# Two-layer trunk: dilated attention, gated recurrence, layer norms and squared-ReLU FFNs

A Trainium2 kernel in Tile, and a series of changes to it. Each change is traced through the code, then its result is given.

The kernel runs one dilated-attention layer and one gated-recurrence layer, each followed by `outproj_ln` and `ffn`, with activations kept transposed and split into hi and lo F32R parts so that three matmuls stand for one fp32 product. While TensorE projects one unit or head, closures in the list `fill` (`pend` inside `hgrn`) run the previous unit's attention or recurrence steps between the projections, with ScalarE and VectorE evacuating PSUM banks. Nearly all [P, 1024] tiles share tag "u" with NSLOT = 30 slots, and PSUM is divided among the tags mm (3 banks), s (2), pt (2) and o (1). `outproj_ln` projects six of eight row blocks for six row tiles while the last `fill` and `tail` finish blocks 6 and 7, then a second loop adds those and normalises. Semaphores are generated from the tracked reads and writes of each tile, and a slot passes on once every access to its earlier tile is done.

## The inputs

The reference program's inputs, by name, type and shape:

~~~text
x: float32 [1, 1024, 1024]
attn_w_in: float32 [1, 1024, 9216]
attn_w_out: float32 [1, 1024, 1024]
hgrn_w_in: float32 [1, 1024, 3072]
hgrn_w_out: float32 [1, 1024, 1024]
hgrn_norm_g: float32 [1, 1024]
lb_logits: float32 [2, 1024]
ln_mix_g: float32 [2, 1024]
ln_mix_b: float32 [2, 1024]
ln_ffn_g: float32 [2, 1024]
ln_ffn_b: float32 [2, 1024]
ffn_w_up: float32 [2, 1024, 4096]
ffn_w_down: float32 [2, 4096, 1024]
~~~

## The kernel

This version passes the check below.

~~~python
import math
from contextlib import ExitStack
import concourse.bass as bass
import concourse.tile as tile
from concourse import mybir
from concourse.masks import make_identity
from concourse._compat import with_exitstack
F32 = mybir.dt.float32
F32R = mybir.dt.float32r
U8 = mybir.dt.uint8
AF = mybir.ActivationFunctionType
ALU = mybir.AluOpType
AX = mybir.AxisListType
P = 128
D = 1024
S = 1024
NK = D // P
HD = 64
NPAIR = 8
DIL = (1, 4, 16)
NG = 3
FF = 4096
NFF = FF // P
ALPHA = 4 ** 0.25
LN_EPS = 1e-5
RMS_EPS = 1e-6
CH = 64
NCH = S // CH
NSLOT = 30
@with_exitstack
def trunk_kernel(
    ctx: ExitStack,
    tc: tile.TileContext,
    x: bass.AP,
    xT: bass.AP,
    w_attn: bass.AP,
    w_attn_out: bass.AP,
    w_hgrn: bass.AP,
    w_hgrn_out: bass.AP,
    hgrn_g: bass.AP,
    lb_logits: bass.AP,
    ln_mix_g: bass.AP,
    ln_mix_b: bass.AP,
    ln_ffn_g: bass.AP,
    ln_ffn_b: bass.AP,
    w_up: bass.AP,
    w_down: bass.AP,
    cos_t: bass.AP,
    sin_t: bass.AP,
    masks: bass.AP,
    cmask: bass.AP,
    smask: bass.AP,
    out: bass.AP,
):
    nc = tc.nc
    cp = ctx.enter_context(tc.tile_pool(name="cp", bufs=1))
    xp = ctx.enter_context(tc.tile_pool(name="xp", bufs=1))
    up = ctx.enter_context(tc.tile_pool(name="up", bufs=NSLOT))
    wp = ctx.enter_context(tc.tile_pool(name="wp", bufs=3))
    sp = ctx.enter_context(tc.tile_pool(name="sp", bufs=4))
    ps = ctx.enter_context(tc.tile_pool(name="ps", bufs=1, space=bass.MemoryType.PSUM))
    dp = ctx.enter_context(tc.tile_pool(name="dp", bufs=1, space=bass.MemoryType.DRAM))
    def U(name, dt=F32):
        return up.tile([P, 1024], dt, name=name, tag="u")
    def bank(tag, name):
        return ps.tile([P, 512], F32, name=name, tag=tag, bufs={"mm": 3, "s": 2, "pt": 2, "o": 1}[tag])
    def small(shape, name, bufs=4):
        return sp.tile(shape, F32, name=name, tag=name, bufs=bufs)
    act = nc.scalar.activation
    nc.scalar.preload_act_table_set("natural_log_exp_and_others")
    ident = cp.tile([P, P], F32, name="ident")
    make_identity(nc, ident)
    eps_ln = cp.tile([P, 1], F32, name="eps_ln")
    nc.gpsimd.memset(eps_ln, LN_EPS)
    eps_rms = cp.tile([P, 1], F32, name="eps_rms")
    nc.gpsimd.memset(eps_rms, RMS_EPS)
    one = cp.tile([P, 1], F32, name="one")
    nc.gpsimd.memset(one, 1.0)
    def split(raw, hi, lo):
        act(hi, raw, AF.Copy)
        nc.vector.tensor_sub(lo, raw, hi.bitcast(F32))
    def w_load(ap, name):
        raw = U(name + "r")
        nc.sync.dma_start(raw, ap)
        hi = U(name + "h", F32R)
        lo = U(name + "l", F32R)
        split(raw, hi, lo)
        return hi, lo
    def new_xT(half, name):
        return (xp.tile([P, NK, 512], F32R, name=f"{name}h{half}", tag=f"xh{half}"),
                xp.tile([P, NK, 512], F32R, name=f"{name}l{half}", tag=f"xl{half}"))
    def proj(w, xs):
        wh = w[0].rearrange("p (k c) -> p k c", c=P)
        wl = w[1].rearrange("p (k c) -> p k c", c=P)
        o = bank("mm", "pmm")
        for k in range(NK):
            nc.tensor.matmul(o, wh[:, k], xs[0][:, k], start=k == 0, stop=False)
            nc.tensor.matmul(o, wh[:, k], xs[1][:, k], start=False, stop=False)
            nc.tensor.matmul(o, wl[:, k], xs[0][:, k], start=False, stop=k == NK - 1)
        return o
    def rows(ps_t, a, w, t, dm, ks, start, stop):
        n = len(ks)
        for i, k in enumerate(ks):
            ah, al = a[k]
            wh, wl = w[k]
            c = slice(dm * 512, dm * 512 + 512)
            nc.tensor.matmul(ps_t, ah(t), wh[:, c], start=start and i == 0, stop=False)
            nc.tensor.matmul(ps_t, ah(t), wl[:, c], start=False, stop=False)
            nc.tensor.matmul(ps_t, al(t), wh[:, c], start=False, stop=stop and i == n - 1)
    def bcast_rows(ap, name):
        t = U(name)
        nc.sync.dma_start(t, ap.rearrange("(o d) -> o d", o=1).broadcast_to([P, D]))
        return t
    def ln_math(z, gB, bB):
        st = small([P, 2, 6], "lnst")
        for i in range(2):
            nc.vector.bn_stats(st[:, i], z[:, i * 512:(i + 1) * 512])
        mv = small([P, 2], "lnmv")
        nc.vector.bn_aggr(mv, st)
        w = small([P, 4], "lnw")
        act(w[:, 0:1], mv[:, 1:2], AF.Ln, bias=eps_ln)
        act(w[:, 1:2], w[:, 0:1], AF.Exp, scale=-0.5)
        r = w[:, 1:2]
        nc.vector.tensor_scalar(w[:, 2:3], mv[:, 1:2], LN_EPS, r, op0=ALU.add, op1=ALU.mult)
        nc.vector.tensor_scalar(w[:, 2:3], w[:, 2:3], r, -0.5, op0=ALU.mult, op1=ALU.mult)
        nc.vector.tensor_scalar(w[:, 3:4], w[:, 2:3], 1.5, r, op0=ALU.add, op1=ALU.mult)
        nb = small([P, 1], "lnnb")
        nc.vector.tensor_scalar(nb, mv[:, 0:1], w[:, 3:4], -1.0, op0=ALU.mult, op1=ALU.mult)
        act(z, z, AF.Identity, bias=nb, scale=w[:, 3:4])
        nc.vector.tensor_mul(z, z, gB)
        nc.gpsimd.tensor_add(z, z, bB)
    def ln_tr(t, z, xs):
        hi, lo = xs[t // 4]
        c = slice((t % 4) * P, (t % 4) * P + P)
        for j in range(2):
            pt = bank("pt", "lnpt")
            for i in range(4):
                k = j * 4 + i
                nc.tensor.transpose(pt[:, i * P:(i + 1) * P], z[:, k * P:(k + 1) * P], ident)
            pv = pt.rearrange("p (k c) -> p k c", c=P)
            act(hi[:, j * 4:j * 4 + 4, c], pv, AF.Copy)
            nc.vector.tensor_sub(lo[:, j * 4:j * 4 + 4, c], pv, hi[:, j * 4:j * 4 + 4, c].bitcast(F32))
    def attention():
        cosT = U("cosT")
        sinT = U("sinT")
        xs = []
        for h in range(2):
            xs.append(new_xT(h, "x"))
        w0 = []
        for h in range(2):
            for kk in range(4):
                raw = U("xraw")
                nc.sync.dma_start(raw, xT[h, :, kk * 1024:(kk + 1) * 1024])
                split(raw.rearrange("p (k c) -> p k c", c=512), xs[h][0][:, kk * 2:kk * 2 + 2],
                      xs[h][1][:, kk * 2:kk * 2 + 2])
                if h == 0 and kk == 0:
                    w0.append(w_load(w_attn[0], "w"))
        nc.sync.dma_start(cosT, cos_t)
        nc.sync.dma_start(sinT, sin_t)
        mask = cp.tile([P, 384], F32, name="mask")
        nc.sync.dma_start(mask, masks)
        ml = cp.tile([P, 2, NG, 256], F32, name="ml")
        nc.gpsimd.memset(ml, 1.0)
        fdram = dp.tile([2 * NPAIR, NG, S], F32, name="fdram")
        mdram = dp.tile([4, 2, NG * 4, S], F32, name="mdram")
        units = [(qd * 2 + pl, g) for qd in range(4) for pl in range(2) for g in range(NG)]
        blocks = []
        for (pr, g) in units:
            for t in range(3):
                blocks.append((g * 3 + t) * NPAIR + pr)
        loaded = {}
        def prefetch(i):
            if i < len(blocks) and i not in loaded:
                loaded[i] = w0[0] if i == 0 else w_load(w_attn[blocks[i]], "w")
        def cls(tl, g):
            d = DIL[g]
            return tl if d == 1 else tl.rearrange("p (r n) -> p n r", r=d)
        def nat(ap, g):
            d = DIL[g]
            return ap if d == 1 else ap.rearrange("p (n r) -> p n r", r=d)
        def rope(e, g, nm):
            rot = U("rot")
            for b4 in range(4):
                o = (b4 ^ 1) * 32
                nc.sync.dma_start(rot[b4 * 32:b4 * 32 + 32, :], e[o:o + 32, :])
            qT = U(nm)
            nc.vector.tensor_mul(cls(qT, g), nat(e, g), nat(cosT, g))
            nc.gpsimd.tensor_mul(rot, rot, sinT)
            nc.vector.tensor_add(cls(qT, g), cls(qT, g), nat(rot, g))
            return qT
        def pieces(pr, g, qT, kT, vT, og, sS):
            hc = g * 4 + (pr % 2) * 2
            st = {}
            def has_prev(b):
                return (g == 0 and b > 0) or (g == 1 and b % 2 == 1)
            def vtrans():
                vn = U("vn")
                for j in range(2):
                    pt = bank("pt", "vpt")
                    for i in range(4):
                        b = j * 4 + i
                        nc.tensor.transpose(pt[:, i * P:(i + 1) * P], vT[:, b * P:(b + 1) * P], ident)
                    nc.vector.tensor_copy(vn[:, j * 512:(j + 1) * 512], pt)
                st["vn"] = vn
            def qk(b0):
                sb = [bank("s", "s").rearrange("p (b k) -> p b k", b=2) for _ in range(2)]
                for j in range(2):
                    b = b0 + j
                    prev = has_prev(b)
                    n = 256 if prev else 128
                    k0 = (b - 1 if prev else b) * P
                    for h in range(2):
                        nc.tensor.matmul(sb[h][:, j, :n], qT[h * HD:(h + 1) * HD, b * P:(b + 1) * P],
                                         kT[h * HD:(h + 1) * HD, k0:k0 + n], start=True, stop=True,
                                         skip_group_check=True)
                for j in range(2):
                    b = b0 + j
                    prev = has_prev(b)
                    n = 256 if prev else 128
                    m = mask[:, 0:256] if prev else (mask[:, 256:384] if g == 2 else mask[:, 128:256])
                    p = wp.tile([P, 2, 256], F32, name="p", tag="p")
                    for h in range(2):
                        nm = sS[:, 0, hc + h, b:b + 1]
                        nc.vector.tensor_tensor_reduce(p[:, h, :n], sb[h][:, j, :n], m, -0.125, 3.0e38,
                                                       op0=ALU.add, op1=ALU.min, accum_out=nm)
                    for h in range(2):
                        act(p[:, h, :n], p[:, h, :n], AF.Exp, bias=sS[:, 0, hc + h, b:b + 1], scale=-1.0,
                            accum_out=sS[:, 1, hc + h, b:b + 1])
                    st["p", b] = p
            def ptr(b):
                p = st.pop(("p", b))
                nb = 2 if has_prev(b) else 1
                pt = bank("pt", "ppt")
                for h in range(2):
                    for i in range(nb):
                        nc.tensor.transpose(pt[:, (h * nb + i) * P:(h * nb + i + 1) * P],
                                            p[:, h, i * P:(i + 1) * P], ident)
                pts = wp.tile([P, 512], F32, name="pts", tag="pts")
                if b % 2:
                    nc.vector.tensor_copy(pts[:, :2 * nb * P], pt[:, :2 * nb * P])
                else:
                    act(pts[:, :2 * nb * P], pt[:, :2 * nb * P], AF.Copy)
                st["pt", b] = pts
            def pv(b):
                if b % 4 == 0:
                    st["o"] = bank("o", "o")
                o = st["o"]
                pts = st.pop(("pt", b))
                nb = 2 if has_prev(b) else 1
                for i in range(nb):
                    kb = b - nb + 1 + i
                    for h in range(2):
                        nc.tensor.matmul(o[h * HD:(h + 1) * HD, (b % 4) * P:(b % 4 + 1) * P],
                                         st["vn"][:, kb * P + h * HD:kb * P + (h + 1) * HD],
                                         pts[:, (h * nb + i) * P:(h * nb + i + 1) * P],
                                         start=i == 0, stop=i == nb - 1, skip_group_check=True)
                if b % 4 == 3:
                    hb = b // 4
                    d = DIL[g]
                    if d == 1:
                        act(og[:, hb * 512:(hb + 1) * 512], o, AF.Copy)
                    else:
                        r = d // 2
                        act(og.rearrange("p (n r) -> p r n", r=d)[:, hb * r:(hb + 1) * r, :],
                            o.rearrange("p (r n) -> p r n", r=r), AF.Copy)
            return [
                [vtrans, lambda: qk(0)],
                [lambda: ptr(0), lambda: ptr(1), lambda: qk(2)],
                [lambda: pv(0), lambda: pv(1), lambda: ptr(2), lambda: ptr(3), lambda: qk(4)],
                [lambda: pv(2), lambda: pv(3), lambda: ptr(4), lambda: ptr(5), lambda: qk(6)],
                [lambda: pv(4), lambda: pv(5), lambda: ptr(6), lambda: ptr(7)],
                [lambda: pv(6), lambda: pv(7)],
            ]
        def combine_tr(qd, sS):
            pt = bank("pt", "mpt")
            for w in range(2):
                nc.tensor.transpose(pt[:96, w * P:(w + 1) * P], sS[:, w].rearrange("p a b -> p (a b)"), ident)
            sr = wp.tile([96, 256], F32, name="sr", tag="p")
            nc.vector.tensor_copy(sr, pt[:96, 0:256])
            for w in range(2):
                nc.sync.dma_start(mdram[qd, w].rearrange("a (b q) -> (a b) q", q=P), sr[:, w * P:(w + 1) * P])
            for g in range(NG):
                d = DIL[g]
                n = 256 // d
                for w in range(2):
                    for i in range(4):
                        dst = ml[32 * i:32 * i + 4, w, g, :]
                        src = mdram[qd, w, g * 4:g * 4 + 4, :]
                        if d == 1:
                            nc.sync.dma_start(dst, src[:, i * 256:(i + 1) * 256])
                        else:
                            nc.sync.dma_start(dst.rearrange("p (r n) -> p r n", r=d),
                                              src.rearrange("p (r n) -> p r n", r=d)[:, :, i * n:(i + 1) * n])
        def combine(qd, ogs, oN):
            def cv(tl, g):
                d = DIL[g]
                return tl if d == 1 else tl.rearrange("p (r n) -> p n r", r=d)
            m = ml[:, 0]
            l = ml[:, 1]
            v = nc.vector
            mn = wp.tile([P, 256], F32, name="mn", tag="p")
            v.tensor_tensor(nat(mn, 1), nat(m[:, 0], 1), cv(m[:, 1], 1), op=ALU.min)
            v.tensor_tensor(nat(mn, 2), nat(mn, 2), cv(m[:, 2], 2), op=ALU.min)
            for g in range(NG):
                v.tensor_sub(cv(m[:, g], g), nat(mn, g), cv(m[:, g], g))
            act(m, m, AF.Exp)
            v.tensor_mul(l, l, m)
            den = wp.tile([P, 256], F32, name="den", tag="p")
            v.tensor_add(nat(den, 1), nat(l[:, 0], 1), cv(l[:, 1], 1))
            v.tensor_add(nat(den, 2), nat(den, 2), cv(l[:, 2], 2))
            v.reciprocal(den, den)
            for g in range(NG):
                v.tensor_mul(nat(l[:, g], g), cv(m[:, g], g), nat(den, g))
            for q in range(4):
                nc.sync.dma_start(fdram[qd * 4:qd * 4 + 4, :, q * 256:(q + 1) * 256], l[32 * q:32 * q + 4])
            for pl in range(2):
                h0 = qd * 4 + pl * 2
                acc = ogs[pl][0]
                for g in range(NG):
                    fb = U("fb")
                    for h in range(2):
                        nc.sync.dma_start(fb[h * HD:(h + 1) * HD, :],
                                          fdram[h0 + h, g:g + 1, :].broadcast_to([HD, S]))
                    eng = nc.gpsimd if g == 1 else nc.vector
                    eng.tensor_mul(ogs[pl][g], ogs[pl][g], fb)
                nc.vector.tensor_add(acc, acc, ogs[pl][2])
                nc.vector.tensor_add(acc, acc, ogs[pl][1])
                oN.append(acc)
        oN = []
        fill = None
        tail = None
        prefetch(0)
        ui = 0
        for qd in range(4):
            sS = small([P, 2, NG * 4, 8], "stats", 2)
            ogs = [[None] * NG for _ in range(2)]
            for pl in range(2):
                pr = qd * 2 + pl
                for g in range(NG):
                    es = []
                    res = []
                    for t in range(3):
                        bi = ui * 3 + t
                        prefetch(bi + 1)
                        w = loaded[bi]
                        e = U("e" if t < 2 else "vT")
                        for h in range(2):
                            o = proj(w, xs[h])
                            if t < 2:
                                act(e[:, h * 512:(h + 1) * 512], o, AF.Copy)
                            else:
                                d = DIL[g]
                                if d == 1:
                                    act(e[:, h * 512:(h + 1) * 512], o, AF.Copy)
                                else:
                                    n = 512 // d
                                    act(e.rearrange("p (r n) -> p n r", r=d)[:, h * n:(h + 1) * n, :],
                                        o.rearrange("p (n r) -> p n r", r=d), AF.Copy)
                            if fill is not None:
                                for f in fill[t * 2 + h]:
                                    f()
                        res.append(rope(e, g, "qT" if t == 0 else "kT") if t < 2 else e)
                        del loaded[bi]
                    if tail is not None:
                        for f in tail:
                            f()
                        tail = None
                    ogs[pl][g] = U("og")
                    fill = pieces(pr, g, *res, ogs[pl][g], sS)
                    ui += 1
            tail = [lambda qd=qd, sS=sS: combine_tr(qd, sS), lambda qd=qd, ogs=ogs: combine(qd, ogs, oN)]
        return oN, fill, tail
    def outproj_ln(w_dram, oN, fill, tail, resid, gB_ap, bB_ap, name):
        a = {}
        w = {}
        xo = [new_xT(h, name + "o") for h in range(2)]
        def split_k(k, h):
            split(oN[k][:, h * 512:(h + 1) * 512], xo[h][0][:, k], xo[h][1][:, k])
        for k in range(NK):
            a[k] = (lambda t, k=k: xo[t // 4][0][:, k, (t % 4) * P:(t % 4) * P + P],
                    lambda t, k=k: xo[t // 4][1][:, k, (t % 4) * P:(t % 4) * P + P])
        for h in range(2):
            for k in range(6):
                if h == 0:
                    w[k] = w_load(w_dram[k], "wo")
                split_k(k, h)
        z = []
        step = 0
        NA = 6
        for t in range(8):
            zt = U("z")
            nc.sync.dma_start(zt, resid(t))
            z.append(zt)
        for t in range(NA):
            for dm in range(2):
                o = bank("mm", "pmm")
                rows(o, a, w, t, dm, range(6), True, True)
                c = slice(dm * 512, dm * 512 + 512)
                nc.vector.scalar_tensor_tensor(z[t][:, c], z[t][:, c], ALPHA, o, op0=ALU.mult, op1=ALU.add)
                if step < len(fill):
                    for f in fill[step]:
                        f()
                step += 1
                if step == len(fill):
                    for f in tail:
                        f()
                    for k in (6, 7):
                        w[k] = w_load(w_dram[k], "wo")
        for h in range(2):
            for k in (6, 7):
                split_k(k, h)
        gB = bcast_rows(gB_ap, "gB")
        bB = bcast_rows(bB_ap, "bB")
        xn = [None, None]
        def tr(t):
            if xn[t // 4] is None:
                xn[t // 4] = new_xT(t // 4, name + "n")
            ln_tr(t, z[t], xn)
        lag = {5: (0, 1), 6: (2, 3), 7: (4, 5)}
        for t in range(8):
            for dm in range(2):
                o = bank("mm", "pmm")
                c = slice(dm * 512, dm * 512 + 512)
                if t < NA:
                    rows(o, a, w, t, dm, (6, 7), True, True)
                    nc.vector.tensor_add(z[t][:, c], o, z[t][:, c])
                else:
                    rows(o, a, w, t, dm, range(8), True, True)
                    nc.vector.scalar_tensor_tensor(z[t][:, c], z[t][:, c], ALPHA, o, op0=ALU.mult, op1=ALU.add)
            ln_math(z[t], gB, bB)
            for u in lag.get(t, ()):
                tr(u)
        xn[1] = xn[1] or new_xT(1, name + "n")
        return z, xn, [lambda: tr(6), lambda: tr(7)]
    def ffn(li, z, xs, late, gB_ap, bB_ap, last):
        wu, wd, hs = {}, {}, {}
        def pre_up(f):
            if f < NFF and f not in wu:
                wu[f] = w_load(w_up[li, f], "wu")
        def pre_down(f):
            if f < NFF and f not in wd:
                wd[f] = w_load(w_down[li, f], "wd")
        def up_evac(f, h, o):
            if h == 0:
                hs[f] = (U("hh", F32R), U("hl", F32R))
            hh, hl = hs[f]
            c = slice(h * 512, (h + 1) * 512)
            r = wp.tile([P, 512], F32, name="r", tag="p")
            act(r, o, AF.Relu)
            nc.gpsimd.tensor_mul(r, r, r)
            act(hh[:, c], r, AF.Copy)
            nc.vector.tensor_sub(hl[:, c], r, hh[:, c].bitcast(F32))
        def up_pair(f0, by_half):
            order = [(f, h) for h in range(2) for f in (f0, f0 + 1)] if by_half else \
                    [(f, h) for f in (f0, f0 + 1) for h in range(2)]
            for f, h in order:
                pre_up(f)
                pre_up(f + 1)
                up_evac(f, h, proj(wu[f], xs[h]))
                if late:
                    late.pop(0)()
            for f in (f0, f0 + 1):
                del wu[f]
        cnt = [0]
        def down(fs, first, done=None):
            a = {}
            for f in fs:
                hh, hl = hs.pop(f)
                a[f] = (lambda t, hh=hh: hh[:, t * P:(t + 1) * P], lambda t, hl=hl: hl[:, t * P:(t + 1) * P])
            w = {f: wd.pop(f) for f in fs}
            for t in range(8):
                for dm in range(2):
                    o = bank("s" if cnt[0] % 2 else "pt", "pdn")
                    cnt[0] += 1
                    rows(o, a, w, t, dm, fs, True, True)
                    c = slice(dm * 512, dm * 512 + 512)
                    if first:
                        nc.vector.scalar_tensor_tensor(z[t][:, c], z[t][:, c], ALPHA, o, op0=ALU.mult, op1=ALU.add)
                    else:
                        nc.vector.tensor_add(z[t][:, c], o, z[t][:, c])
                if done is not None:
                    done(t)
        gB = bB = None
        xn = [None, None]
        def tr(t):
            if xn[t // 4] is None:
                xn[t // 4] = new_xT(t // 4, f"f{li}n")
            ln_tr(t, z[t], xn)
        def done(t):
            ln_math(z[t], gB, bB)
            if last:
                nc.sync.dma_start(out[t * P:(t + 1) * P, :], z[t])
            else:
                nc.sync.dma_start(x3d[t * P:(t + 1) * P, :], z[t])
                if t >= 2:
                    tr(t - 2)
        up_pair(0, True)
        ng = NFF // 2
        for i in range(ng - 2):
            pre_down(2 * i)
            pre_down(2 * i + 1)
            up_pair(2 * i + 2, False)
            down([2 * i, 2 * i + 1], i == 0)
        for f in range(NFF - 4, NFF):
            pre_down(f)
        gB = bcast_rows(gB_ap, "gB")
        bB = bcast_rows(bB_ap, "bB")
        up_pair(NFF - 2, False)
        down(list(range(NFF - 4, NFF)), False, done)
        return xn, [lambda: tr(6), lambda: tr(7)]
    def hgrn_consts():
        lg = cp.tile([P, 2, 8], F32, name="lg")
        nc.sync.dma_start(lg, lb_logits)
        cc = {}
        def c8(name):
            cc[name] = cp.tile([P, 8], F32, name="hc_" + name)
            return cc[name]
        v = nc.vector
        mx = c8("mx")
        v.tensor_tensor(mx, lg[:, 0], lg[:, 1], op=ALU.max)
        e = cp.tile([P, 2, 8], F32, name="hc_e")
        for i in range(2):
            v.tensor_sub(e[:, i], lg[:, i], mx)
        act(e, e, AF.Exp)
        den = c8("den")
        v.tensor_add(den, e[:, 0], e[:, 1])
        v.reciprocal(den, den)
        for i in range(2):
            v.tensor_mul(e[:, i], e[:, i], den)
        lb = c8("lb")
        v.tensor_add(lb, e[:, 0], e[:, 1])
        v.tensor_sub(lb, lb, e[:, 0])
        oml = c8("oml")
        v.tensor_scalar(oml, lb, -1.0, 1.0, op0=ALU.mult, op1=ALU.add)
        def safe_ln(src, name):
            t = c8(name)
            v.tensor_scalar(t, src, 1e-18, None, op0=ALU.max)
            act(t, t, AF.Ln)
            return t
        def cut(t, src, name):
            m = c8(name)
            v.tensor_scalar(m, src, 0.0, None, op0=ALU.is_gt)
            v.tensor_mul(t, t, m)
            v.tensor_scalar(m, m, -1.0, 1e30, op0=ALU.add, op1=ALU.mult)
            v.tensor_add(t, t, m)
        A = safe_ln(lb, "A")
        cut(A, lb, "Am")
        C = safe_ln(oml, "C")
        dd = c8("dd")
        v.tensor_scalar(dd, oml, -1.0, 1.0, op0=ALU.mult, op1=ALU.add)
        iz = c8("iz")
        v.tensor_scalar(iz, dd, 0.0, None, op0=ALU.is_equal)
        v.tensor_scalar(dd, dd, 1e-30, None, op0=ALU.max)
        v.reciprocal(dd, dd)
        v.tensor_mul(dd, dd, lb)
        v.tensor_mul(C, C, dd)
        v.tensor_mul(iz, iz, lb)
        v.tensor_sub(C, C, iz)
        cut(C, oml, "Cm")
        CA = c8("CA")
        v.tensor_sub(CA, C, A)
        g = cp.tile([P, 8], F32, name="hg")
        nc.sync.dma_start(g, hgrn_g)
        cm = cp.tile([P, 512], U8, name="cm")
        cmf = wp.tile([P, 512], F32, name="cmf", tag="p")
        nc.sync.dma_start(cmf, cmask)
        v.tensor_copy(cm, cmf)
        return A, C, CA, g, cm
    def hgrn(xs, late, consts):
        A, C, CA, gT, cm = consts
        aTt = U("aT")
        nc.gpsimd.memset(aTt, 0.0)
        aTs = [aTt[:, 0:512], aTt[:, 512:1024]]
        sm = U("smask")
        nc.sync.dma_start(sm, smask)
        order = [(hd, t) for hd in range(8) for t in (1, 0, 2)]
        loaded = {}
        def prefetch(i):
            if i < len(order) and i not in loaded:
                hd, t = order[i]
                loaded[i] = w_load(w_hgrn[t * 8 + hd], "w")
        def head_pieces(hd, kd, kd2, qd, vT, dec, oNt):
            st = {}
            def trans(src, name):
                d = U(name)
                for j in range(2):
                    pt = bank("pt", "hpt")
                    for i in range(4):
                        b = j * 4 + i
                        nc.tensor.transpose(pt[:, i * P:(i + 1) * P], src[:, b * P:(b + 1) * P], ident)
                    act(d[:, j * 512:(j + 1) * 512], pt, AF.Copy)
                st[name] = d
            def amat(j):
                s = bank("s", "as")
                for i in range(4):
                    t = j * 4 + i
                    nc.tensor.matmul(s[:, i * P:(i + 1) * P], kd[:, t * P:(t + 1) * P], qd[:, t * P:(t + 1) * P],
                                     start=True, stop=True, skip_group_check=True)
                nc.vector.copy_predicated(aTs[j], cm, s)
            def kv(j):
                if j == 0:
                    st["S"] = [U("stA"), U("stB")]
                kb = [bank("s", "kvps") for _ in range(2)]
                cs = [c for c in range(j * 8, j * 8 + 8) if c < NCH - 1]
                for c in cs:
                    r = slice((c % 2) * CH, (c % 2) * CH + CH)
                    t = c // 2
                    nc.tensor.matmul(kb[c % 2][:, (t % 4) * P:(t % 4 + 1) * P], st["k2n"][r, t * P:(t + 1) * P],
                                     st["vn"][r, t * P:(t + 1) * P], start=True, stop=True, skip_group_check=True)
                for c in cs:
                    dst = state(c + 1)
                    kvc = kb[c % 2][:, (c // 2 % 4) * P:(c // 2 % 4 + 1) * P]
                    if c == 0:
                        nc.vector.tensor_copy(dst, kvc)
                    else:
                        nc.vector.scalar_tensor_tensor(dst, state(c), dec[:, c:c + 1], kvc,
                                                       op0=ALU.mult, op1=ALU.add)
            def state(c):
                return st["S"][c // 8][:, (c % 8) * P:(c % 8 + 1) * P]
            def omat(j):
                o = bank("o", "ho")
                for i in range(4):
                    t = j * 4 + i
                    cs = slice(i * P, (i + 1) * P)
                    nc.tensor.matmul(o[:, cs], aTs[j][:, cs], st["vn"][:, t * P:(t + 1) * P],
                                     start=True, stop=False, skip_group_check=True)
                    for c in (2 * t, 2 * t + 1):
                        if c == 0:
                            continue
                        nc.tensor.matmul(o[(c % 2) * CH:(c % 2) * CH + CH, cs], qd[:, c * CH:(c + 1) * CH],
                                         state(c), start=False, stop=c % 2 == 1, skip_group_check=True)
                sq = wp.tile([P, 512], F32, name="sq", tag="p")
                act(sq, o, AF.Square)
                w = small([P, 4, 4], "rms")
                nc.vector.tensor_reduce(w[:, 0], sq.rearrange("p (t e) -> p t e", e=P), axis=AX.X, op=ALU.add)
                nc.vector.tensor_scalar(w[:, 0], w[:, 0], 1.0 / P, RMS_EPS, op0=ALU.mult, op1=ALU.add)
                act(w[:, 1], w[:, 0], AF.Ln)
                act(w[:, 1], w[:, 1], AF.Exp, scale=-0.5)
                nc.vector.tensor_mul(w[:, 2], w[:, 0], w[:, 1])
                nc.vector.tensor_mul(w[:, 2], w[:, 2], w[:, 1])
                nc.vector.tensor_scalar(w[:, 2], w[:, 2], -0.5, 1.5, op0=ALU.mult, op1=ALU.add)
                nc.vector.tensor_mul(w[:, 3], w[:, 2], w[:, 1])
                on = wp.tile([P, 512], F32, name="on", tag="pts")
                nc.vector.tensor_mul(on.rearrange("p (t e) -> p t e", e=P), o.rearrange("p (t e) -> p t e", e=P),
                                     w[:, 3].unsqueeze(2).broadcast_to([P, 4, P]))
                st["on", j] = on
            def otr(j):
                on = st.pop(("on", j))
                pt = bank("pt", "opt")
                for i in range(4):
                    nc.tensor.transpose(pt[:, i * P:(i + 1) * P], on[:, i * P:(i + 1) * P], ident)
                act(oNt[:, j * 512:(j + 1) * 512], pt, AF.Identity, scale=gT[:, hd:hd + 1])
            return [
                [lambda: trans(vT, "vn"), lambda: trans(kd2, "k2n")],
                [lambda: amat(0), lambda: amat(1)],
                [lambda: kv(0)],
                [lambda: kv(1), lambda: omat(0)],
                [lambda: omat(1)],
                [lambda: otr(0)],
                [lambda: otr(1)],
            ]
        oN = []
        pend = []
        prefetch(0)
        n = 0
        for hd in range(8):
            e = {}
            slots = [(t, h) for t in (1, 0, 2) for h in range(2)]
            if hd == 0:
                slots = [(t, h) for h in range(2) for t in (1, 0, 2)]
                for i in range(3):
                    prefetch(i)
            seen = set()
            cur = {}
            for t, h in slots:
                bi = hd * 3 + (1, 0, 2).index(t)
                prefetch(bi)
                prefetch(bi + 1)
                if t not in e:
                    e[t] = U(("qe", "ze", "vTh")[t])
                o = proj(loaded[bi], xs[h])
                act(e[t][:, h * 512:(h + 1) * 512], o, AF.Copy)
                if pend:
                    for f in pend.pop(0):
                        f()
                if late:
                    late.pop(0)()
                if h == 1 and t == 1:
                    z = e[1]
                    a1 = U("a1")
                    act(a1, z, AF.Abs)
                    act(a1, a1, AF.Exp, scale=-1.0)
                    act(a1, a1, AF.Ln, bias=one)
                    ls = U("ls")
                    nc.vector.scalar_tensor_tensor(ls, z, 0.0, a1, op0=ALU.min, op1=ALU.subtract)
                    nc.vector.scalar_tensor_tensor(z, z, 0.0, a1, op0=ALU.max, op1=ALU.add)
                    act(a1, ls, AF.Abs, bias=CA[:, hd:hd + 1])
                    act(a1, a1, AF.Exp, scale=-1.0)
                    act(a1, a1, AF.Ln, bias=one)
                    nc.vector.tensor_scalar(ls, ls, C[:, hd:hd + 1], A[:, hd:hd + 1], op0=ALU.add, op1=ALU.max)
                    nc.vector.tensor_add(ls, ls, a1)
                    nc.vector.tensor_tensor_scan(a1, sm, ls, 0.0, op0=ALU.mult, op1=ALU.add)
                    b = a1
                    bl = b.rearrange("p (c i) -> p c i", i=CH)[:, :, CH - 1:CH]
                    nc.gpsimd.tensor_add(z, z, b)
                    act(ls, z, AF.Exp, bias=C[:, hd:hd + 1], scale=-1.0)
                    zv = z.rearrange("p (c i) -> p c i", i=CH)
                    nc.vector.tensor_tensor(zv, bl.broadcast_to([P, NCH, CH]), zv, op=ALU.subtract)
                    act(z, z, AF.Exp, bias=C[:, hd:hd + 1])
                    dec = small([P, NCH], "dec", 2)
                    act(dec, bl.rearrange("p c i -> p (c i)"), AF.Exp)
                    cur.update(kd=ls, kd2=z, dec=dec, b=b)
                if h == 1 and t == 0:
                    q = e[0]
                    a3 = U("a3")
                    act(a3, q, AF.Abs)
                    act(a3, a3, AF.Exp, scale=-1.0)
                    act(a3, a3, AF.Ln, bias=one)
                    nc.vector.scalar_tensor_tensor(a3, q, 0.0, a3, op0=ALU.min, op1=ALU.subtract)
                    nc.gpsimd.tensor_add(a3, a3, cur["b"])
                    act(a3, a3, AF.Exp)
                    nc.vector.tensor_mul(q, q, a3)
                    cur["qd"] = q
            for i in range(3):
                del loaded[hd * 3 + i]
            oNt = U("oN")
            oN.append(oNt)
            new = head_pieces(hd, cur["kd"], cur["kd2"], cur["qd"], e[2], cur["dec"], oNt)
            pend = [(pend[i] if i < len(pend) else []) + new[i] for i in range(len(new))]
        return oN, pend, []
    x3d = dp.tile([S, D], F32, name="x3d")
    oN, fill, tail = attention()
    z, xs, late = outproj_ln(w_attn_out, oN, fill, tail, lambda t: x[t * P:(t + 1) * P, :],
                             ln_mix_g[0], ln_mix_b[0], "a")
    hc = hgrn_consts()
    xs, late = ffn(0, z, xs, late, ln_ffn_g[0], ln_ffn_b[0], False)
    oN, fill, tail = hgrn(xs, late, hc)
    z, xs, late = outproj_ln(w_hgrn_out, oN, fill, tail, lambda t: x3d[t * P:(t + 1) * P, :],
                             ln_mix_g[1], ln_mix_b[1], "h")
    ffn(1, z, xs, late, ln_ffn_g[1], ln_ffn_b[1], True)
def _constants():
    import numpy as np
    f = np.float32
    half = HD // 2
    inv = (f(10000.0) ** (-np.arange(half, dtype=f) * f(2.0 / HD))).astype(f)
    ang = inv[:, None] * np.arange(S, dtype=f)[None, :]
    c, s = np.cos(ang).astype(f), np.sin(ang).astype(f)
    cos_t = np.concatenate([c, c, c, c], 0)
    sin_t = np.concatenate([-s, s, -s, s], 0)
    qi = np.arange(P)[:, None]
    kj = np.arange(P)[None, :]
    neg = f(-1.0e30)
    prev = np.where(kj >= qi, f(0), neg)
    own = np.where(kj <= qi, f(0), neg)
    pk = np.where((kj <= qi) & (kj // 64 == qi // 64), f(0), neg)
    masks = np.concatenate([prev, own, pk], 1).astype(f)
    cm = ((kj >= qi) & (kj // CH == qi // CH)).astype(f)
    cmask = np.tile(cm, (1, 4))
    sm = np.ones((P, S), f)
    sm[:, ::CH] = 0.0
    return {"cos_t": cos_t, "sin_t": sin_t, "masks": masks, "cmask": cmask, "smask": sm}
def _arrays(inputs):
    import numpy as np
    i = {k: np.asarray(v) for k, v in inputs.items()}
    def cols(w):
        n = w.shape[-1] // P
        return w.reshape(NK, P, n, P).transpose(2, 1, 0, 3).reshape(n, P, NK * P)
    x = i["x"][0]
    xt = x.T.reshape(NK, P, 2, 512).transpose(2, 1, 0, 3).reshape(2, P, NK * 512)
    arr = {
        "x": x,
        "xT": xt,
        "w_attn": cols(i["attn_w_in"][0]),
        "w_attn_out": i["attn_w_out"][0].reshape(NK, P, D),
        "w_hgrn": cols(i["hgrn_w_in"][0]),
        "w_hgrn_out": i["hgrn_w_out"][0].reshape(NK, P, D),
        "hgrn_g": i["hgrn_norm_g"][0].reshape(8, P).T,
        "lb_logits": i["lb_logits"].reshape(2, 8, P).transpose(2, 0, 1),
        "ln_mix_g": i["ln_mix_g"],
        "ln_mix_b": i["ln_mix_b"],
        "ln_ffn_g": i["ln_ffn_g"],
        "ln_ffn_b": i["ln_ffn_b"],
        "w_up": np.stack([cols(i["ffn_w_up"][l]) for l in range(2)]),
        "w_down": i["ffn_w_down"].reshape(2, NFF, P, D),
    }
    arr.update(_constants())
    return {k: np.ascontiguousarray(v) for k, v in arr.items()}
def kernel(**inputs):
    import numpy as np
    import concourse.bacc as _bacc
    import concourse.tile as _tile
    from concourse import mybir as _mybir
    from concourse.bass_utils import run_bass_kernel_spmd as _run
    nc = _bacc.Bacc("TRN2", target_bir_lowering=False, num_devices=1)
    arrays = {f"in_{k}_dram": v for k, v in _arrays(inputs).items()}
    args = [nc.dram_tensor(k, v.shape, _mybir.dt.from_np(v.dtype), kind="ExternalInput").ap()
            for k, v in arrays.items()]
    o = nc.dram_tensor("out_0_dram", (S, D), F32, kind="ExternalOutput").ap()
    with _tile.TileContext(nc) as tc:
        trunk_kernel(tc, *args, o)
    r = _run(nc, [arrays], core_ids=[0])
    return r.results[0]["out_0_dram"].reshape(1, S, D)
~~~

## The check

Each version is built for the chip and then run in the instruction-level simulator with its race detector on. The run must end, and the outputs must be finite and agree with the reference within bounds. A version can fail by a data race (a PSUM bank conflict among them), a semaphore race, a deadlock, NaN or inf, wrong values, a read of memory that it has not written, or a refusal by the build. The simulator fills memory that was never written with NaN and refuses most reads of bytes that still belong to an earlier tile. Tile gives a tile its slot at its first write; tiles of one tag take their slots in the order in which the code first writes them, while other ready work may be reordered; a deadlock over slots is found when the kernel is built.

## Change 1, to the kernel above

~~~diff
--- before.py
+++ after.py
@@ -313,7 +313,8 @@
                 v.tensor_mul(nat(l[:, g], g), cv(m[:, g], g), nat(den, g))
             for q in range(4):
                 nc.sync.dma_start(fdram[qd * 4:qd * 4 + 4, :, q * 256:(q + 1) * 256], l[32 * q:32 * q + 4])
-            for pl in range(2):
+        def combine_mul(qd, pl, ogs, oN):
+            if True:
                 h0 = qd * 4 + pl * 2
                 acc = ogs[pl][0]
                 for g in range(NG):
@@ -328,7 +329,7 @@
                 oN.append(acc)
         oN = []
         fill = None
-        tail = None
+        tail = {}
         prefetch(0)
         ui = 0
         for qd in range(4):
@@ -361,14 +362,15 @@
                                     f()
                         res.append(rope(e, g, "qT" if t == 0 else "kT") if t < 2 else e)
                         del loaded[bi]
-                    if tail is not None:
-                        for f in tail:
-                            f()
-                        tail = None
                     ogs[pl][g] = U("og")
                     fill = pieces(pr, g, *res, ogs[pl][g], sS)
+                    for i, f in tail.items():
+                        fill[i].append(f)
+                    tail = {}
                     ui += 1
-            tail = [lambda qd=qd, sS=sS: combine_tr(qd, sS), lambda qd=qd, ogs=ogs: combine(qd, ogs, oN)]
+            tail = {0: lambda qd=qd, sS=sS: combine_tr(qd, sS), 2: lambda qd=qd, ogs=ogs: combine(qd, ogs, oN),
+                    4: lambda qd=qd, ogs=ogs: combine_mul(qd, 0, ogs, oN),
+                    5: lambda qd=qd, ogs=ogs: combine_mul(qd, 1, ogs, oN)}
         return oN, fill, tail
     def outproj_ln(w_dram, oN, fill, tail, resid, gB_ap, bB_ap, name):
         a = {}
@@ -387,11 +389,14 @@
         z = []
         step = 0
         NA = 6
-        for t in range(8):
-            zt = U("z")
-            nc.sync.dma_start(zt, resid(t))
-            z.append(zt)
+        def load_z(t):
+            while len(z) <= min(t, 7):
+                zt = U("z")
+                nc.sync.dma_start(zt, resid(len(z)))
+                z.append(zt)
+        load_z(1)
         for t in range(NA):
+            load_z(t + 2)
             for dm in range(2):
                 o = bank("mm", "pmm")
                 rows(o, a, w, t, dm, range(6), True, True)
@@ -400,10 +405,10 @@
                 if step < len(fill):
                     for f in fill[step]:
                         f()
+                elif step - len(fill) in tail:
+                    tail[step - len(fill)]()
                 step += 1
                 if step == len(fill):
-                    for f in tail:
-                        f()
                     for k in (6, 7):
                         w[k] = w_load(w_dram[k], "wo")
         for h in range(2):
@@ -618,7 +623,7 @@
             def state(c):
                 return st["S"][c // 8][:, (c % 8) * P:(c % 8 + 1) * P]
             def omat(j):
-                o = bank("o", "ho")
+                o = bank("o" if j == 0 else "s", "ho")
                 for i in range(4):
                     t = j * 4 + i
                     cs = slice(i * P, (i + 1) * P)
@@ -654,8 +659,8 @@
                 [lambda: trans(vT, "vn"), lambda: trans(kd2, "k2n")],
                 [lambda: amat(0), lambda: amat(1)],
                 [lambda: kv(0)],
-                [lambda: kv(1), lambda: omat(0)],
-                [lambda: omat(1)],
+                [lambda: kv(1)],
+                [lambda: omat(0), lambda: omat(1)],
                 [lambda: otr(0)],
                 [lambda: otr(1)],
             ]
@@ -727,7 +732,7 @@
             oN.append(oNt)
             new = head_pieces(hd, cur["kd"], cur["kd2"], cur["qd"], e[2], cur["dec"], oNt)
             pend = [(pend[i] if i < len(pend) else []) + new[i] for i in range(len(new))]
-        return oN, pend, []
+        return oN, pend, {}
     x3d = dp.tile([S, D], F32, name="x3d")
     oN, fill, tail = attention()
     z, xs, late = outproj_ln(w_attn_out, oN, fill, tail, lambda t: x[t * P:(t + 1) * P, :],
~~~

The change splits combine into combine and combine_mul, spreads both over later fill steps, loads z tiles lazily in outproj_ln, and moves omat(1) to an "s" bank. Two things are to be checked: whether each fb of the last combine_mul calls can get a "u" slot beside w, ogs and z, and whether the "s" bank given to omat(1) is free of kv and amat results still needed.

Fill has six steps, so `if step == len(fill):` loads w[6] and w[7] at the end of step 5; with the first six pairs that makes 16 w tiles. At t = 5 `load_z(t + 2)` completes the 8 z tiles. qT, kT, vT and vn ended with fill, while the six og of the last quad wait for `combine_mul`. 16 + 8 + 6 = 30 = NSLOT. Step 10 (t = 5, dm = 0) calls `combine_mul(qd, 0, ogs, oN)`, and its first fb is tile 31.

Every holder waits on that fb. The og are read by `eng.tensor_mul(ogs[pl][g], ogs[pl][g], fb)` and what follows it. The w tiles are last read in the second loop and the z tiles later still, in `ffn`. The second loop's first `rows` needs block 6 of xo; `split_k` makes that block from oN[6], the sum `combine_mul` produces. The circle closes with no slot returned.

The "s" banks are sound: kv(1) moves its products into state and amat copies into `aTs[j]`, both SBUF, ahead of omat(1) in code. The build ends in a slot deadlock.

Verdict: it deadlocks.

Result: the version deadlocked.

~~~text
DeadlockException: Deadlock detected!
Tile fb_9078 (needed by I-9079, InstDMACopy from kernel.py::323) is waiting for a slot of tag 'u' of pool 'up' (bufs=30); all of that tag's slots are held by og_6753, og_7192, og_7541, og_7874, og_8235, og_8578, woh_8585, woh_8593, woh_8601, woh_8609, woh_8617, woh_8625, woh_8912, woh_8918, wol_8586, wol_8594, wol_8602, wol_8610, wol_8618, wol_8626, wol_8913, wol_8919, z_8643, z_8645, z_8647, z_8744, z_8848, z_8922, z_8995, z_9056.
If the tiles on a line above must be live at the same time, raise bufs= for their tag or give some of them another tag.
  line 804, in kernel: with _tile.TileContext(nc) as tc:
~~~

## Change 2, to the kernel above

~~~diff
--- before.py
+++ after.py
@@ -387,11 +387,14 @@
         z = []
         step = 0
         NA = 6
-        for t in range(8):
-            zt = U("z")
-            nc.sync.dma_start(zt, resid(t))
-            z.append(zt)
+        def load_z(t):
+            while len(z) <= min(t, 7):
+                zt = U("z")
+                nc.sync.dma_start(zt, resid(len(z)))
+                z.append(zt)
+        load_z(1)
         for t in range(NA):
+            load_z(t + 2)
             for dm in range(2):
                 o = bank("mm", "pmm")
                 rows(o, a, w, t, dm, range(6), True, True)
~~~

The change replaces the up-front loading of all eight z tiles in outproj_ln with load_z, which stays two tiles ahead of the first projection loop. Two things are to be checked: whether every z entry is loaded before either loop reads it, and whether the new first-write order of z among the fill, fb and "wo" tiles leaves each a "u" slot that can be released in time.

`load_z(1)` makes z[0] and z[1]; trip t then calls `load_z(t + 2)`, capped by `min(t, 7)`. Trip t reads only z[t], already listed, and trip 5 adds z[7], so all eight exist before the second loop. `resid(len(z))` keeps the row blocks in order.

At the last "wo" load before the loop, attention holds oN[0] to oN[5], five written og, qT, kT, vT, 12 w tiles and a raw: 27 of 30. `split_k` frees the six oN. Fill step 3 holds 12 w, 4 z, six og, qT, kT and vn: 25. After step 5, 12 + 6 + 5 z = 23 remain, and six fb at once make 29. The combine frees four og, leaving 19; w[6] and w[7] with both raws make 25, and the finished set is 16 + 2 + 8 = 26.

In the hgrn call 12 w, 3 z, oN[6], aT, kd, kd2, qd, vT, vn and k2n are 23. Then stA, stB, z[3] and z[4] come in as vT, kd2 and kd go: 24. Every tile finds a slot.

Verdict: it passes the check.

Result: the version passed the check.

## Change 3, on top of change 2

~~~diff
--- before.py
+++ after.py
@@ -313,7 +313,8 @@
                 v.tensor_mul(nat(l[:, g], g), cv(m[:, g], g), nat(den, g))
             for q in range(4):
                 nc.sync.dma_start(fdram[qd * 4:qd * 4 + 4, :, q * 256:(q + 1) * 256], l[32 * q:32 * q + 4])
-            for pl in range(2):
+        def combine_mul(qd, pl, ogs, oN):
+            if True:
                 h0 = qd * 4 + pl * 2
                 acc = ogs[pl][0]
                 for g in range(NG):
@@ -328,7 +329,7 @@
                 oN.append(acc)
         oN = []
         fill = None
-        tail = None
+        tail = {}
         prefetch(0)
         ui = 0
         for qd in range(4):
@@ -361,14 +362,15 @@
                                     f()
                         res.append(rope(e, g, "qT" if t == 0 else "kT") if t < 2 else e)
                         del loaded[bi]
-                    if tail is not None:
-                        for f in tail:
-                            f()
-                        tail = None
                     ogs[pl][g] = U("og")
                     fill = pieces(pr, g, *res, ogs[pl][g], sS)
+                    for i, f in tail.items():
+                        fill[i].append(f)
+                    tail = {}
                     ui += 1
-            tail = [lambda qd=qd, sS=sS: combine_tr(qd, sS), lambda qd=qd, ogs=ogs: combine(qd, ogs, oN)]
+            tail = {0: lambda qd=qd, sS=sS: combine_tr(qd, sS), 2: lambda qd=qd, ogs=ogs: combine(qd, ogs, oN),
+                    4: lambda qd=qd, ogs=ogs: combine_mul(qd, 0, ogs, oN),
+                    5: lambda qd=qd, ogs=ogs: combine_mul(qd, 1, ogs, oN)}
         return oN, fill, tail
     def outproj_ln(w_dram, oN, fill, tail, resid, gB_ap, bB_ap, name):
         a = {}
@@ -403,12 +405,11 @@
                 if step < len(fill):
                     for f in fill[step]:
                         f()
+                elif step - len(fill) in tail:
+                    tail[step - len(fill)]()
                 step += 1
-                if step == len(fill):
-                    for f in tail:
-                        f()
-                    for k in (6, 7):
-                        w[k] = w_load(w_dram[k], "wo")
+        for k in (6, 7):
+            w[k] = w_load(w_dram[k], "wo")
         for h in range(2):
             for k in (6, 7):
                 split_k(k, h)
@@ -621,7 +622,7 @@
             def state(c):
                 return st["S"][c // 8][:, (c % 8) * P:(c % 8 + 1) * P]
             def omat(j):
-                o = bank("o", "ho")
+                o = bank("o" if j == 0 else "s", "ho")
                 for i in range(4):
                     t = j * 4 + i
                     cs = slice(i * P, (i + 1) * P)
@@ -657,8 +658,8 @@
                 [lambda: trans(vT, "vn"), lambda: trans(kd2, "k2n")],
                 [lambda: amat(0), lambda: amat(1)],
                 [lambda: kv(0)],
-                [lambda: kv(1), lambda: omat(0)],
-                [lambda: omat(1)],
+                [lambda: kv(1)],
+                [lambda: omat(0), lambda: omat(1)],
                 [lambda: otr(0)],
                 [lambda: otr(1)],
             ]
@@ -730,7 +731,7 @@
             oN.append(oNt)
             new = head_pieces(hd, cur["kd"], cur["kd2"], cur["qd"], e[2], cur["dec"], oNt)
             pend = [(pend[i] if i < len(pend) else []) + new[i] for i in range(len(new))]
-        return oN, pend, []
+        return oN, pend, {}
     x3d = dp.tile([S, D], F32, name="x3d")
     oN, fill, tail = attention()
     z, xs, late = outproj_ln(w_attn_out, oN, fill, tail, lambda t: x[t * P:(t + 1) * P, :],
~~~

The change splits combine_mul out of combine, runs the pieces as numbered fill steps, moves the "wo" loads for 6 and 7 after the first loop, and puts omat(1) in an "s" bank. Two things are to be checked: whether every tail step runs before split_k reads oN[6] and oN[7], and whether "u" slots suffice while ogs of the previous quad live on into later units.

The attention fill has 6 steps and the first loop in `outproj_ln` has 6 × 2 = 12, numbered 0 to 11. `elif step - len(fill) in tail:` with keys 0, 2, 4, 5 fires at steps 6, 8, 10 and 11. `oN.append(acc)` therefore adds oN[6] at step 10 and oN[7] at step 11, and the "wo" loads and `split_k` for 6 and 7 follow the loop. For hgrn the tail is `{}` and all eight oN already exist.

Inside attention the tail is appended to the first unit's fill and runs during the second unit. In the last quad that unit holds cosT and sinT, 4 oN, 6 old og, 5 weight tiles, the new qT, kT and vT, the first unit's og and vn: 22. Three fb at step 4 make 25; two og then go, and the next three fb make 23. In `outproj_ln`, step 10 holds 12 w, 8 z and 6 og, 26, and three fb make 29; the second `combine_mul` reaches 24 + 3 = 27. With 30 slots, each fb is placed and its og released.

Verdict: it passes the check.

Result: the version passed the check.

## Change 4, on top of change 3

~~~diff
--- before.py
+++ after.py
@@ -389,14 +389,11 @@
         z = []
         step = 0
         NA = 6
-        def load_z(t):
-            while len(z) <= min(t, 7):
-                zt = U("z")
-                nc.sync.dma_start(zt, resid(len(z)))
-                z.append(zt)
-        load_z(1)
+        for t in range(8):
+            zt = U("z")
+            nc.sync.dma_start(zt, resid(t))
+            z.append(zt)
         for t in range(NA):
-            load_z(t + 2)
             for dm in range(2):
                 o = bank("mm", "pmm")
                 rows(o, a, w, t, dm, range(6), True, True)
~~~

The change removes load_z and again loads all eight z tiles before the first projection loop of outproj_ln, leaving the "wo" loads for 6 and 7 after it. Two things are to be checked: whether w, ogs, z and the last unit's qT, kT, vT and vn fit together in the NSLOT slots, and whether hgrn's final head pieces find "u" slots beside the eight z tiles.

When fill starts in the attention call, 12 w, 8 z, five written og, qT, kT and vT are live: 28. vtrans adds vn, 29, and its transposes end vT. The sixth og is first written at step 3, with qT, kT and vn still live: 12 + 8 + 6 + 3 = 29. The z loads wait on nothing later, because `split_k` frees oN[0] to oN[5] without needing a "u" slot. After step 5, 26 remain; three fb make 29, two og go, and the next three make 27. The "wo" loads come after both `combine_mul` calls: 12 + 8 + 2 = 22, plus two sets of raw, hi and lo, is 28.

In the hgrn call 12 w, 8 z, oN[6], aT, kd, kd2, qd and vT make 26. The two trans calls add vn and k2n, 28, and end vT and kd2; amat ends kd, leaving 25. stA and stB make 27, and omat ends qd, aT, vn and the states before otr(0) first writes oN[7]. With oN[0] to oN[5] freed, neither call needs more than 29 of 30 slots at once.

Verdict: it passes the check.

Result: the version passed the check.

## Change 5, on top of change 3

~~~diff
--- before.py
+++ after.py
@@ -389,14 +389,11 @@
         z = []
         step = 0
         NA = 6
-        def load_z(t):
-            while len(z) <= min(t, 7):
-                zt = U("z")
-                nc.sync.dma_start(zt, resid(len(z)))
-                z.append(zt)
-        load_z(1)
+        for t in range(8):
+            zt = U("z")
+            nc.sync.dma_start(zt, resid(t))
+            z.append(zt)
         for t in range(NA):
-            load_z(t + 2)
             for dm in range(2):
                 o = bank("mm", "pmm")
                 rows(o, a, w, t, dm, range(6), True, True)
@@ -408,8 +405,9 @@
                 elif step - len(fill) in tail:
                     tail[step - len(fill)]()
                 step += 1
-        for k in (6, 7):
-            w[k] = w_load(w_dram[k], "wo")
+                if step == len(fill):
+                    for k in (6, 7):
+                        w[k] = w_load(w_dram[k], "wo")
         for h in range(2):
             for k in (6, 7):
                 split_k(k, h)
~~~

The change loads all eight z tiles before the first projection loop of outproj_ln and moves the "wo" loads for 6 and 7 to the step where fill ends. Two things are to be checked: whether those w_load tiles and the later fb tiles can get "u" slots while w, z and ogs are held, and whether combine_mul has filled oN[6] and oN[7] before split_k reads them.

After fill step 5 the attention call holds 12 w tiles, 8 z and the last quad's six og: 26 of 30. `if step == len(fill):` then traces `w_load` for 6 and 7. For k = 6, raw, hi and lo reach 29, and raw goes once lo is computed: 28. For k = 7, raw is 29 and hi is 30. The lo tile is the 31st.

That lo is first written by `nc.vector.tensor_sub(lo, raw, hi.bitcast(F32))`, which also is raw's last reader, so raw stays. No og leaves before `combine_mul` at steps 10 and 11, whose fb tiles are first written after lo in the same tag and so queue behind it. The w tiles are last read in the second loop and the z tiles later still, in `ffn`; the second loop needs w[7] whole, and block 6 of xo made from oN[6]. Each of the 30 holders waits on the lo that waits for one of them.

Code order at the other place is right: oN[6] and oN[7] are appended at steps 10 and 11, ahead of `split_k`. The scheduler never gets there; the slots deadlock.

Verdict: it deadlocks.

Result: the version deadlocked.

~~~text
DeadlockException: Deadlock detected!
Tile wol_8925 (needed by I-8927, InstTensorTensor from kernel.py::81) is waiting for a slot of tag 'u' of pool 'up' (bufs=30); all of that tag's slots are held by og_6753, og_7192, og_7541, og_7874, og_8235, og_8578, woh_8585, woh_8593, woh_8601, woh_8609, woh_8617, woh_8625, woh_8918, woh_8924, wol_8586, wol_8594, wol_8602, wol_8610, wol_8618, wol_8626, wol_8919, wor_8922, z_8643, z_8645, z_8647, z_8649, z_8651, z_8653, z_8655, z_8657.
If the tiles on a line above must be live at the same time, raise bufs= for their tag or give some of them another tag.
  line 801, in kernel: with _tile.TileContext(nc) as tc:
~~~
